# A change to a kernel

A Trainium2 kernel in raw Bass. Each change is traced through the code before it is run; then its result is given, and at the end why.

## The inputs

From the reference program:

~~~python
D_MODEL = 1024
BATCH = 1
SEQ = 1024
DEPTH = 1
CHUNK = 64
Q_BLOCK = 128
HEAD_DIM = 64
N_HEADS_FOX = 8
N_HEADS_DSA = 8
IDX_HEADS = 8
IDX_DIM = 64
TOPK_MAX = 256
ROPE_THETA = 10000.0
N_GROUPS = 4
EXPERTS_PER_GROUP = 8
N_EXPERTS = N_GROUPS * EXPERTS_PER_GROUP
TOP_K_INNER = 2
D_EXPERT = 512
EPS = 1e-6
W_FOX = N_HEADS_FOX * HEAD_DIM
W_DSA = N_HEADS_DSA * HEAD_DIM
IN_SPLITS = (W_FOX, W_FOX, W_FOX, N_HEADS_FOX,
             W_DSA, HEAD_DIM, HEAD_DIM,
             IDX_HEADS * IDX_DIM, IDX_DIM, IDX_HEADS,
             D_MODEL, D_MODEL)
IN_COLS = 3 * W_FOX + N_HEADS_FOX + W_DSA + 2 * HEAD_DIM + IDX_HEADS * IDX_DIM + IDX_DIM + IDX_HEADS + 2 * D_MODEL
POOL_WINDOWS = (2, 4, 8, 16)
POOL_GROUPS = len(POOL_WINDOWS)
POOL_WIDTH = D_MODEL // 2
POOL_GROUP_DIM = POOL_WIDTH // POOL_GROUPS
RNN_WIDTH = D_MODEL
RNN_HEADS = 16
RNN_HEAD_DIM = RNN_WIDTH // RNN_HEADS
RNN_CONV = 4
LRU_C = 8.0
D_FF = 3 * D_MODEL
FFN_CONV = 3
PLE_DIM = 256
N_BRANCH = 2
def setup_inputs(seed=0):
    out = dict(first_inputs(seed))
    for name, value in second_inputs(seed + 1).items():
        if name != "x":
            out[name + "_2"] = value
    return out
def setup_inputs(seed=0):
    import zlib
    import numpy as np
    out = dict(_drawn_inputs(seed))
    spreads = {}
    factors = {'norm1_g': 4.293,
     'b_gate': 8.0,
     'qn_fox': 8.0,
     'kn_fox': 8.0,
     'qn_dsa': 8.0,
     'kn_dsa': 8.0,
     'router_b_grp': 33.189,
     'router_b_exp': 30.842,
     'b_rg_gates_2': 21.748,
     'ffn_conv_b_2': 5.176,
     'g_ple_gate_2': 8.0,
     'g_ple_post_2': 3.818,
     'norm2_g': 3.838,
     'g_mix_pre_2': 2.877,
     'g_mix_post_2': 3.319,
     'pool_scale_2': 3.786,
     'g_ffn_post_2': 3.512}
    for name, (base, spread) in spreads.items():
        noise = np.random.default_rng([zlib.crc32(name.encode()), seed]).standard_normal(out[name].shape)
        drawn = base * np.exp(spread * noise) if base else spread * noise
        out[name] = __import__('jax').numpy.asarray(drawn.astype(out[name].dtype))
    for name, factor in factors.items():
        out[name] = (out[name] * factor).astype(out[name].dtype)
    return out
~~~

## The kernel

This version passes the check below. Parts that the changes do not touch are left out, as marked.

~~~python
from contextlib import ExitStack
import numpy as np
import concourse.bass as bass
from concourse import mybir
F32 = mybir.dt.float32
F32R = mybir.dt.float32r
BF16 = mybir.dt.bfloat16
I32 = mybir.dt.int32
ACT = mybir.ActivationFunctionType
ALU = mybir.AluOpType
AX = mybir.AxisListType
ds = bass.ds
P = 128
D = 1024
T = 1024
KD = D // P
NB = T // P
HALF = 512
# ... lines 19 to 24 left out
N_GRP, N_EXP, PER_GRP = 4, 32, 8
FE = 512
D_FF = 3072
POOL_WINDOWS = (2, 4, 8, 16)
LRU_C = 8.0
SLOTS = (2 * T + N_EXP * (P - 1)) // P
# ... lines 31 to 39 left out
class Chain:
# ... lines 41 to 49 left out
    def enter(self, i, per):
        self.off, self.start, self.per = i * per, self.n, per
    def leave(self, count):
        assert self.n - self.start == self.per, (self.n - self.start, self.per)
        self.n, self.off = self.start + self.per * count, 0
# ... lines 55 to 68 left out
        _at += _n
# ... lines 70 to 76 stand in the diff
for _name, _n in ITEMS:
    N0[_name] = _at
# ... lines 79 to 83 left out
def program(nc, A, out):
    alloc = nc.alloc_sbuf_tensor_at
    sems, suffix = {}, ""
    def S(name):
        if name not in sems:
            sems[name] = nc.alloc_semaphore(name=name + suffix)
        return sems[name]
# ... lines 91 to 100 left out
    o_bh, o_bl, o_c = o_b, o_b + 32768, o_b + 65536
# ... lines 102 to 105 left out
    Ah = alloc("Ah", [P, KD, T], F32R, offset=o_ah)
    Al = alloc("Al", [P, KD, T], F32R, offset=o_al)
    Bh = alloc("Bh", [P, KD, T], F32R, offset=o_bh)
    Bl = alloc("Bl", [P, KD, T], F32R, offset=o_bl)
    C = alloc("C", [P, KD, T], F32, offset=o_c)
    TT = alloc("TT", [P, 4, T], F32, offset=o_t)
    def small(name, shape, dt=F32):
        n = int(np.prod(shape[1:])) * (2 if dt == BF16 else 4)
        return alloc(name, shape, dt, offset=place((n + 31) // 32 * 32))
    ident = small("ident", [P, P])
# ... lines 116 to 132 left out
    def vec(name, j=0, n=1):
        return VEC[:, VCOL[name] + j:VCOL[name] + j + n]
# ... lines 135 to 166 left out
    R = lambda name, shape, off, dt=F32: alloc(name, shape, dt, offset=o_bh + 4096 + off)
# ... lines 168 to 183 left out
    rLf = R("rLf", [SLOTS + 1, P], 11296)
# ... lines 185 to 189 left out
    WTOK = small("WTOK", [P, 2, NB])
# ... lines 191 to 210 left out
    G12 = alloc("G12", [P, 2, NB, D], F32, offset=o_bl)
    RG = alloc("RG", [P, KD, T], F32, offset=o_bh)
    UP = alloc("UP", [P, 4, T], F32, offset=o_bl)
# ... lines 214 to 220 stand in the diff
    BG = alloc("BG", [P, KD, T], F32, offset=o_bl)
    PR = alloc("PR", [P, NB, 256], F32, offset=o_bl + 16384)
    pTh = alloc("pTh", [P, 2, T], F32R, offset=o_bl)
    pTl = alloc("pTl", [P, 2, T], F32R, offset=o_bl + 8192)
    assert at <= 229344, at
    acc = [nc.alloc_psum_tensor(f"acc{i}", [P, T], F32) for i in range(2)]
    XX = nc.alloc_psum_tensor("XX", [P, T], F32)
    X = [XX[:, i * HALF:(i + 1) * HALF] for i in range(2)]
    Y = nc.alloc_psum_tensor("Y", [P, T], F32)
    dram = lambda name, shape, dt=F32: nc.dram_tensor(name, shape, dt).ap()
# ... lines 231 to 236 left out
    ys = dram("ys", [2 * T, D])
# ... lines 238 to 243 left out
    w_lo, w_used = S("w_lo"), S("w_used")
    acc_free = [S("acc_free0"), S("acc_free1")]
# ... lines 246 to 250 left out
    W2 = A["w_in_2"][0].rearrange("(k p) n -> p k n", p=P)
# ... lines 252 to 258 left out
    landed = {}
# ... lines 260 to 266 left out
    block = stage.enter_context(nc.Block())
    chains = {}
    def chain(e, name):
        if name not in chains:
            chains[name] = Chain(e, S(f"{name}_step"))
        chains[name].e = e
        return chains[name]
    taken = [0, 0]
    def take(r):
        taken[r] += 1
        return taken[r] - 1 or None
    def product_run(pe, n0, n, ih, il, k=KD, k0=0):
        with pe.Fori(0, n // 2) as i:
            for r in range(2):
                product(pe, n0 + 2 * i + r, r, ih, il, k, k0, free=i + taken[r])
        taken[0] += n // 2
        taken[1] += n // 2
    def load(sp, n, r, src, k=KD, m=P, first=False, part=0):
        if not first:
            sp.wait_ge(w_lo, n - 1)
        sp.dma_start(wraw[:, r, 0:k, part:part + m], src).then_inc(w_land[r], 16)
    def load_run(sp, n0, n, src_of, k=KD):
        with sp.Fori(0, n // 2) as i:
            for r in range(2):
                load(sp, n0 + 2 * i + r, r, src_of(2 * i + r), k)
    def split(pool, n, r, land, k=KD, m=P, first=False):
        ch = chain(pool, "pool")
# ... lines 294 to 300 left out
    def split_run(pool, n0, n, k=KD):
        ch = chain(pool, "pool")
# ... lines 303 to 307 left out
    def product(pe, n, r, ih, il, k=KD, k0=0, m=P, free=None, ready=None, after=None, ahead=None):
# ... lines 309 to 324 left out
        last.then_inc(w_used, 1)
        if after is not None:
            after(k - 1)
    def ada_load(sp, dst, q, k, landed_sem):
        sp.dma_start(dst, A["ada_w"][0, k * P:(k + 1) * P, q * D:(q + 1) * D]).then_inc(landed_sem, 16)
# ... lines 330 to 341 left out
    def _(pool):
        ch = chain(pool, "pool")
# ... lines 344 to 351 left out
        ch(pool.affine_select(out=causb[:], in_=causb[:], compare_op=ALU.is_ge, fill=NEG, base=0,
# ... lines 353 to 359 stand in the diff
            sp.dma_start(xrows[:, b, :], A["x"][0, b * P:(b + 1) * P, :]).then_inc(S("x_in"), 16)
        for t, tile in enumerate(VECTORS):
            for name, n in tile:
                r0 = VCOL[name] - t * P
                if n == 1:
                    for h in range(2):
                        sp.dma_start(vrows[r0:r0 + 1, t, h * HD:(h + 1) * HD], A[name]).then_inc(S("vec_in"), 16)
# ... lines 367 to 369 left out
        sp.dma_start(fb[:], A["b_fgt"].broadcast_to([P, NH])).then_inc(S("vec_in"), 16)
        sp.dma_start(posi[:], A["positions"].broadcast_to([P, T])).then_inc(S("pos_in"), 16)
# ... lines 372 to 376 left out
        for n in range(2):
            load(sp, n, n, W1[:, :, C_IQ + n * P:C_IQ + (n + 1) * P], first=True)
        sp.wait_ge(S("xT_done"), 8)
# ... lines 380 to 390 stand in the diff
            if free is not None:
                pe.wait_ge(acc_free[m % 2], free)
            for b in range(NB):
                last = pe.transpose(acc[m % 2][:, b * P:(b + 1) * P], xrows[:, b, m * P:(m + 1) * P], ident[:])
            last.then_inc(S("xT_ps"), 1)
# ... lines 396 to 404 stand in the diff
            act.sem_inc(acc_free[m % 2], 1)
            act.sem_inc(S("xT_done"), 1)
# ... lines 407 to 417 stand in the diff
                dve.wait_ge(S(f"m_land{k}"), 16 * (q + 1))
                ada_rows(dve, ch, TT[:, 2 + q, :], adaraw[:, k, :], k)
            dve.sem_inc(S("ada_sum"), 1)
# ... lines 421 to 427 stand in the diff
        def _(act):
            ch = chain(act, "act")
# ... lines 430 to 438 left out
        def _(pe):
            if not on_pe:
                pe.wait_ge(S(tag + "_sum"), KD)
            for m in range(KD if on_pe else 1):
                if on_pe:
                    pe.wait_ge(S(tag + "_sq"), m + 1)
                add_mean(pe, tmp[:, m % 2 if on_pe else 2, :], m == 0, m == KD - 1 or not on_pe,
                         tag + ("_sum" if on_pe else "_mean"))
# ... lines 447 to 457 left out
    def add_mean(pe, squares, first, last, done):
        for h in range(2):
            ins = pe.matmul(Y[:, h * HALF:(h + 1) * HALF], meanD[:], squares[:, h * HALF:(h + 1) * HALF],
                            start=first, stop=last)
        ins.then_inc(S(done), 1)
    def root(act, tag, r, mean_done):
        ch = chain(act, "act")
        act.wait_ge(S(mean_done[0]), mean_done[1])
        ch(act.activation(r, Y[:], ACT.Ln, bias=eps[:]))
        ch(act.activation(r, r, ACT.Exp, scale=-0.5))
        act.sem_inc(S(tag + "_root"), 1)
    def newton_step(dve, ch, tag, r, t):
        dve.wait_ge(S(tag + "_root"), 1)
        ch(dve.scalar_tensor_tensor(t, r, -0.5, r, ALU.mult, ALU.mult))
        ch(dve.scalar_tensor_tensor(t, Y[:], EPS, t, ALU.add, ALU.mult))
        ch(dve.scalar_tensor_tensor(r, t, 1.5, r, ALU.add, ALU.mult))
# ... lines 474 to 517 left out
    def _(pe):
        for q in range(2):
            ada_columns(pe, TT[:, 2 + q, :], X[1][:, (1 - q) * 8:(1 - q) * 8 + 8], q + 1)
# ... lines 521 to 534 left out
    row = lambda t, j: t[:, ds(j, 1), :].rearrange("p a n -> p (a n)")
# ... lines 536 to 579 left out
    def _(pool):
        for n in range(Q0 + 12):
            split(pool, n, n % 2, landed[n], m=HD + 16 if n == 5 else P, first=n < 2)
# ... lines 583 to 653 left out
        ch = chain(act, "act")
# ... lines 655 to 777 left out
        ch = chain(dve, "dve")
# ... lines 779 to 800 left out
        z, e, l, t, fz, before = (FZ[:, k, :, :] for k in (0, 1, 2, 3, 4, 5))
# ... lines 802 to 980 left out
        ch = chain(dve, "dve")
# ... lines 982 to 1024 left out
    def _(act):
        ch = chain(act, "act")
# ... lines 1027 to 1058 left out
        for j in range(8):
            src = OF if j < 4 else OD
            act.activation(Ah[:, j, :], src[:, j % 4, :], ACT.Copy).then_inc(S("o_hi"), 1)
    @block.vector
    def _(dve):
        ch = chain(dve, "dve")
        for j in range(8):
            dve.wait_ge(S("o_hi"), 8 if j == 4 else j + 1)
            src = OF if j < 4 else OD
            ch(dve.tensor_tensor(Al[:, j, :], src[:, j % 4, :], Ah[:, j, :].bitcast(F32), ALU.subtract))
            dve.sem_inc(S("o_lo"), 1)
    @block.sync
    def _(sp):
# ... lines 1072 to 1080 left out
        sp.wait_ge(S("o_lo"), 8)
        for m in range(2):
            gate_pair(m, m)
        with sp.Fori(1, 4) as i:
            for r in range(2):
                weights(2 * i + r)
                sp.wait_ge(S("merged"), 2 * i + r - 1)
# ... lines 1088 to 1091 left out
    def _(pool):
        split_run(pool, N0["proj"], 16, k=4)
# ... lines 1094 to 1107 stand in the diff
        with dve.Fori(0, 4) as i:
            ch.enter(i, 8)
            for r in range(2):
                m = 2 * i + r
                dve.wait_ge(S(f"gate_in{r}"), i * 32 + 32)
                for g in range(2):
                    dve.wait_ge(w_used, 2 * m + N0["proj"] + g + 1)
                    ch(dve.tensor_tensor(TT[:, 2 * r + g, :], TT[:, 2 * r + g, :], acc[g][:], ALU.mult))
                    dve.sem_inc(acc_free[g], 1)
# ... lines 1117 to 1120 left out
                dve.sem_inc(S("merged"), 1)
            ch.leave(4)
        dve.wait_ge(S("x0T_in"), 16)
        for m in range(KD):
            dve.wait_ge(w_used, N0["wout"] + m + 1)
            ch(dve.scalar_tensor_tensor(C[:, m, :], acc[m % 2][:], MOD[:, 16 + m:17 + m], C[:, m, :],
                                        ALU.mult, ALU.add))
            dve.sem_inc(acc_free[m % 2], 1)
            dve.sem_inc(S("x1_done"), 1)
    @block.scalar
    def _(act):
        ch = chain(act, "act")
        with act.Fori(0, 4) as i:
            for r in range(2):
                m = 2 * i + r
                act.wait_ge(S("merge_sum"), m + 1)
                act.activation(row(Bh, m), TT[:, 2 * r, :], ACT.Copy).then_inc(S("merge_hi"), 1)
    @block.sync
    def _(sp):
# ... lines 1140 to 1142 left out
        sp.wait_ge(w_used, N0["wout"] + 8)
        sp.dma_start(rw[:, :, 0:N_GRP], A["router_w_grp"][0].rearrange("(k p) n -> p k n", p=P)).then_inc(S("rt_in"), 16)
        sp.dma_start(rw[:, :, N_GRP:], A["router_w_exp"][0].rearrange("(k p) n -> p k n", p=P)).then_inc(S("rt_in"), 16)
        sp.dma_start(rbias[:, 0:N_GRP], A["router_b_grp"].broadcast_to([P, N_GRP])).then_inc(S("rt_in"), 16)
        sp.dma_start(rbias[:, N_GRP:], A["router_b_exp"].broadcast_to([P, N_EXP])).then_inc(S("rt_in"), 16)
        sp.dma_start(rI[:], A["from_end"].broadcast_to([P, N_EXP])).then_inc(S("rt_in"), 16)
        sp.dma_start(rTk[:], A["result_row"]).then_inc(S("rt_in"), 16)
    def squares_after_merge(act, m):
        if m == 0:
            act.wait_ge(S("merged"), 8)
# ... lines 1153 to 1155 left out
    def _(dve):
        ch = chain(dve, "dve")
        dve.wait_ge(S("rt_in"), 16 * 6)
        ch(dve.tensor_copy(rwh[:], rw[:]))
        ch(dve.tensor_tensor(rwl[:], rw[:], rwh[:].bitcast(F32), ALU.subtract))
        dve.sem_inc(S("rt_split"), 1)
# ... lines 1162 to 1165 left out
    def _(sp):
        sp.dma_start(rZ[:], A["no_row"].broadcast_to([SLOTS + 1, P])).then_inc(S("none_in"), 16)
# ... lines 1168 to 1174 left out
    @block.gpsimd
# ... lines 1176 to 1182 stand in the diff
                                        rTk[:, k, b:b + 1], None).then_inc(S("scattered"), 16)
    @block.tensor
    def _(pe):
# ... lines 1186 to 1199 left out
        for b in range(NB):
            pe.wait_ge(acc_free[b % 2], take(b % 2))
# ... lines 1202 to 1205 left out
        for b in range(NB + 1):
            o = Y[:, HALF + b * N_EXP:HALF + (b + 1) * N_EXP]
            if b < NB:
# ... lines 1209 to 1217 stand in the diff
        act.wait_ge(S("logits"), 1)
        ch(act.activation(rLT[:], Y[0:LOGITS, :], ACT.Copy))
        act.sem_inc(S("logits"), 1)
        for b in range(NB):
            act.wait_ge(S("h2_turned"), b + 1)
            ch(act.activation(hrow[:, b, :], acc[b % 2][:], ACT.Copy))
            act.sem_inc(acc_free[b % 2], 1)
# ... lines 1225 to 1230 left out
    def _(dve):
        ch = chain(dve, "dve")
# ... lines 1233 to 1261 left out
        ch(dve.tensor_reduce(gw, grp, AX.X, ALU.add))
        ch(dve.tensor_scalar(norm, p2, 1.0, None, ALU.add))
# ... lines 1264 to 1270 stand in the diff
        for j in range(T // P):
            ch(dve.scalar_tensor_tensor(taken_by, number, float(j * P), taken_by, ALU.is_gt, ALU.add))
        ch(dve.tensor_tensor_scan(after, taken_by, taken_by, 0.0, ALU.add, ALU.bypass))
# ... lines 1274 to 1280 left out
        for k, o in enumerate((rO1, rO2)):
# ... lines 1282 to 1310 stand in the diff
    @block.sync
    def _(sp):
# ... lines 1313 to 1322 left out
        for q in range(5, UPS):
# ... lines 1324 to 1330 stand in the diff
            e = expert(s + 1)
# ... lines 1332 to 1346 left out
        sp.dma_start(RG[:], tiles(x1T)).then_inc(S("x1T_in"), 16)
# ... lines 1348 to 1472 left out
        slot(end, last=True)
        result(end)
        act.wait_ge(S("ys_free"), n + 1)
        act.sem_inc(S("experts_done"), 1)
    @block.vector
    def _(dve):
# ... lines 1479 to 1502 left out
        def slot(s, first=False, last=False):
# ... lines 1504 to 1517 left out
            dve.tensor_tensor(HTl[:], Y[:, 0:HALF].rearrange("p (m n) -> p m n", m=4), HTh[:].bitcast(F32),
                              ALU.subtract).then_inc(S("h_lo"), 1)
        end = last_slot(dve)
        slot(0, first=True)
        with dve.Fori(1, end) as s:
# ... lines 1523 to 1530 stand in the diff
    stage = ExitStack()
# ... lines 1532 to 1542 stand in the diff
        for m in range(KD):
            sp.wait_ge(S("x2_done"), m + 1)
            sp.dma_start(x2T[m * P:(m + 1) * P, :], C[:, m, :]).then_inc(S("x2T_st"), 16)
        sp.dma_start(pfix[:].rearrange("p g n -> p (g n)"), A["pool_fix"].broadcast_to([P, 64])).then_inc(S("fix_in"), 16)
        sp.wait_ge(S("bd_zero"), 1)
        for g in range(2):
            for h in range(2):
                sp.dma_start(bdr[h * HD:(h + 1) * HD, g, :, h * HD:(h + 1) * HD],
                             A["w_rg_gates_2"][0, g].rearrange("(j h) i o -> h i j o", h=2)[h])\
# ... lines 1552 to 1558 stand in the diff
        for j in range(4):
            split(pool, N0["pool"] + j, j % 2, landed[N0["pool"] + j])
            if j == 1:
# ... lines 1562 to 1569 stand in the diff
            if m >= 2:
                pe.wait_ge(S("x2_done"), m - 1)
            for b in range(NB):
                last = pe.transpose(turn_banks[m % 2][:, b * P:(b + 1) * P], G12[:, 0, b, m * P:(m + 1) * P], ident[:])
            last.then_inc(S("y_turned"), 1)
# ... lines 1575 to 1587 stand in the diff
        act.preload_act_table_set(LN_EXP)
# ... lines 1589 to 1607 stand in the diff
                dve.wait_ge(S("y_turned"), m + 1)
                ch(dve.scalar_tensor_tensor(C[:, m, :], turn_banks[m % 2][:], MOD[:, 40 + m:41 + m], RG[:, m, :],
                                            ALU.mult, ALU.add))
# ... lines 1611 to 1621 stand in the diff
            pe.wait_ge(S("xc_lo"), j + 1)
            pe.wait_ge(S("bd_split"), j + 1)
            pe.wait_ge(S("ri"), j + 1)
            for g in range(2):
                for h in range(2):
# ... lines 1627 to 1629 left out
                    pe.matmul(o, bdh[:, g, :], Bh[:, 1, cols], start=False, stop=False)
                    last = pe.matmul(o, bdl[:, g, :], Bh[:, 0, cols], start=False, stop=True)
            last.then_inc(S("rg_ps"), 1)
# ... lines 1633 to 1647 stand in the diff
        act.sem_inc(S("lru_ln"), 1)
        for r in range(2):
            act.sem_inc(S(f"gates2_st{r}"), 16)
        act.sem_inc(S("ri"), 1)
        def gate_tile(j, r):
            act.wait_ge(S("gate_raw"), 2 * j + r + 1)
            ch(act.activation(TT[:, 2 + r, :], TT[:, 2 + r, :], ACT.Sigmoid))
            act.dma_start(gates2[ds(j * 2 * P + r * P, P), :], TT[:, 2 + r, :]).then_inc(S(f"gates2_st{r}"), 16)
# ... lines 1656 to 1677 left out
            act.sem_inc(S("mult"), 1)
# ... lines 1679 to 1686 left out
        for j in range(KD):
            act.wait_ge(S("rg_raw"), j + 1)
            ch(act.activation(TT[:, j % 2, :], TT[:, j % 2, :], ACT.Gelu_apprx_tanh))
# ... lines 1690 to 1697 stand in the diff
        lam = vec("lru_lambda_2", 0, 8)
# ... lines 1699 to 1726 stand in the diff
        ch(dve.tensor_scalar(z, z, 1e-30, None, ALU.max))
# ... lines 1728 to 1735 left out
        def low(j):
# ... lines 1737 to 1741 left out
            ch(dve.tensor_tensor(Bh[:, 1, :], row(C, j), Bh[:, 0, :].bitcast(F32), ALU.subtract))
            dve.sem_inc(S("xc_lo"), 1)
# ... lines 1744 to 1750 stand in the diff
            gate_raw(j, 0)
# ... lines 1752 to 1769 left out
        with dve.Fori(0, 7) as j:
            ch.enter(j, 11)
# ... lines 1772 to 1807 stand in the diff
        def gate_pair(m, r):
            for g in range(2):
# ... lines 1810 to 1816 stand in the diff
            gate_pair(m, m)
        with sp.Fori(1, 4) as i:
            for r in range(2):
                weights(2 * i + r)
                sp.wait_ge(S("merged"), 2 * i + r - 1)
                gate_pair(2 * i + r, r)
        load_run(sp, N0["wo"], 8, lambda m: WO[:, :, ds(m * P, P)])
        sp.wait_ge(w_used, N0["mix"] + 16)
        sp.wait_ge(S("x2T_st"), 16 * KD)
# ... lines 1826 to 1833 stand in the diff
            for r in range(2):
                split(pool, N0["mix"] + 2 * i + r, r, i * 16 + landed[N0["mix"] + r], (4, 8)[r])
            ch.leave(8)
# ... lines 1837 to 1854 stand in the diff
        with dve.Fori(0, 4) as i:
            ch.enter(i, 8)
            for r in range(2):
                m = 2 * i + r
                dve.wait_ge(S(f"gate_in{r}"), i * 32 + 32)
                for g in range(2):
                    dve.wait_ge(w_used, 2 * m + N0["mix"] + g + 1)
                    ch(dve.tensor_tensor(TT[:, 2 * r + g, :], TT[:, 2 * r + g, :], acc[g][:], ALU.mult))
                    dve.sem_inc(acc_free[g], 1)
# ... lines 1864 to 1867 left out
                dve.sem_inc(S("merged"), 1)
            ch.leave(4)
    @block.scalar
    def _(act):
        ch = chain(act, "act")
        with act.Fori(0, 4) as i:
            for r in range(2):
                m = 2 * i + r
                act.wait_ge(S("merge_sum"), m + 1)
                act.activation(row(Ah, m), TT[:, 2 * r, :], ACT.Copy).then_inc(S("merge_hi"), 1)
    def after_product(tag, n0, gain, residual_in, stored, result, *split):
        def copied(act, m):
            act.wait_ge(w_used, n0 + m + 1)
            ch = chain(act, "act")
            ch(act.activation(C[:, m, :], acc[m % 2][:], ACT.Copy))
            act.sem_inc(acc_free[m % 2], 1)
# ... lines 1884 to 1898 left out
        def _(sp):
            next_weights(sp)
            for m in range(KD):
                sp.wait_ge(S(tag + "_added"), m + 1)
                sp.dma_start(result[m * P:(m + 1) * P, :], C[:, m, :]).then_inc(S(stored), 16)
# ... lines 1904 to 1910 left out
    def _(act):
        for m in range(KD):
            act.wait_ge(S("n4_added"), m + 1)
            split_rows("n5", m, act=act, gain=gain5)
            if m >= 2:
                act.wait_ge(S("n5_sum"), m - 1)
            act.activation(TT[:, m % 2, :], C[:, m, :], ACT.Square).then_inc(S("n5_sq"), 1)
        root(act, "n5", R5, ("n5_sum", KD))
    @block.tensor
    def _(pe):
        def after(j):
            pe.wait_ge(S("n5_sq"), j + 1)
            add_mean(pe, TT[:, j % 2, :], j == 0, j == KD - 1, "n5_sum")
        product(pe, N0["ffn0"], 0, Ah, Al, free=take(0), ready=(S("n5_lo"), 0), after=after)
    CH = D_FF // D
    for c in range(CH):
        n0 = N0[f"ffn{c}"]
        @block.sync
        def _(sp):
            with sp.Fori(0 if c else 1, 8) as j:
                for r in range(2):
                    load(sp, n0 + 2 * j + r, r, WUP[:, :, ds(j * P + (c * D + r * D_FF), P)])
            load_run(sp, n0 + 16, 8, lambda m: WDN[:, c * KD:(c + 1) * KD, ds(m * P, P)])
        @block.gpsimd
        def _(pool):
            split_run(pool, n0, 24)
        @block.tensor
        def _(pe):
            if c == 0:
                product(pe, n0 + 1, 1, Ah, Al, free=take(1))
# ... lines 1941 to 1948 stand in the diff
            if c == 0:
                newton_step(dve, ch, "n5", R5, TT[:, 2, :])
            with dve.Fori(0, 4) as i:
                ch.enter(i, 14)
                for r in range(2):
                    j = 2 * i + r
                    g, u = TT[:, 2 * r, :], TT[:, 1, :]
                    dve.wait_ge(w_used, 2 * j + n0 + 1)
                    ch(dve.tensor_tensor(u, acc[0][:], R5, ALU.mult))
                    dve.sem_inc(acc_free[0], 1)
# ... lines 1959 to 1965 left out
                    dve.wait_ge(w_used, 2 * j + n0 + 2)
                    ch(dve.tensor_tensor(u, acc[1][:], R5, ALU.mult))
                    dve.sem_inc(acc_free[1], 1)
# ... lines 1969 to 1973 left out
                    dve.sem_inc(S("hid_lo"), 1)
# ... lines 1975 to 2017 left out
    def _(sp):
        sp.wait_ge(w_used, N0["ffn2"] + 24)
        sp.dma_start(RG[:], tiles(x3T)).then_inc(S("x3T_in"), 16)
        sp.dma_start(PR[:], A["p_2"][0, 0].rearrange("(b p) n -> p b n", p=P)).then_inc(S("p_in"), 16)
# ... lines 2022 to 2026 left out
    def _(pe):
        pe.wait_ge(S("p_in"), 16)
        for k in range(2):
            pe.wait_ge(acc_free[k], take(k))
            for b in range(NB):
                last = pe.transpose(acc[k][:, b * P:(b + 1) * P], PR[:, b, k * P:(k + 1) * P], ident[:])
            last.then_inc(S("p_turned"), 1)
    mean_square("n7", C, TT, lambda act, m: act.wait_ge(S("n6_added"), m + 1), on_pe=True)
    @block.scalar
    def _(act):
        for k in range(2):
            act.wait_ge(S("p_turned"), k + 1)
            act.activation(pTh[:, k, :], acc[k][:], ACT.Copy).then_inc(S("p_hi"), 1)
    @block.vector
    def _(dve):
        ch = chain(dve, "dve")
        for k in range(2):
            dve.wait_ge(S("p_hi"), k + 1)
            ch(dve.tensor_tensor(pTl[:, k, :], acc[k][:], pTh[:, k, :].bitcast(F32), ALU.subtract))
            dve.sem_inc(acc_free[k], 1)
            dve.sem_inc(S("p_lo"), 1)
# ... lines 2048 to 2050 left out
    def _(sp):
        load_run(sp, N0["plep"] + 2, 6, lambda m: WPP[:, :, ds(m * P + 2 * P, P)], k=2)
        load_run(sp, N0["pleg"], 8, lambda m: WPG[:, :, ds(m * P, P)])
        sp.wait_ge(S("n6_added"), KD)
        sp.wait_ge(S("x4T_st"), 16 * KD)
        sp.dma_start(RG[:], tiles(x4T)).then_inc(S("x4T_in"), 16)
    @block.gpsimd
    def _(pool):
        split_run(pool, N0["plep"], 8, k=2)
        split_run(pool, N0["pleg"], 8)
    @block.tensor
    def _(pe):
        pe.wait_ge(S("p_lo"), 2)
        product_run(pe, N0["plep"], 8, pTh, pTl, 2)
# ... lines 2065 to 2068 left out
        ch = chain(act, "act")
# ... lines 2070 to 2073 left out
    def _(pe):
        pe.wait_ge(S("n7_lo"), KD)
        product_run(pe, N0["pleg"], 8, Ah, Al)
# ... lines 2077 to 2091 left out
        ch = chain(dve, "dve")
# ... lines 2093 to 2101 left out
    def _(pe):
        pe.wait_ge(S("result"), 1)
        for b in range(NB):
            pe.wait_ge(acc_free[b % 2], take(b % 2))
            for m in range(KD):
                last = pe.transpose(acc[b % 2][:, m * P:(m + 1) * P], C[:, m, b * P:(b + 1) * P], ident[:])
            last.then_inc(S("out_turned"), 1)
    @block.sync
    def _(sp):
        for b in range(NB):
            sp.wait_ge(S("out_row"), b + 1)
            sp.dma_start(out[0, b * P:(b + 1) * P, :], AF[:, b, :]).then_inc(S("out_st"), 16)
        sp.wait_ge(S("out_st"), 16 * NB)
# ... lines 2115 to 2146 left out
~~~

## The check

Each version is built for the chip and then run in the instruction-level simulator with its race detector on. The run must end, and the outputs must be finite and agree with the reference within bounds. A version can fail by a data race, a semaphore race, a deadlock, NaN or inf, wrong values, a read of memory that it has not written, or a refusal by the build. The simulator fills memory that was never written with NaN and refuses most reads of bytes that still belong to an earlier tile.

## Change 1, to the kernel above

~~~diff
--- before.py
+++ after.py
@@ -70,7 +70,7 @@
 C_FQ, C_FK, C_FV, C_FL, C_DQ, C_DK, C_DV, C_IQ, C_IK, C_IW, C_G = (
     0, 512, 1024, 1536, 1544, 2056, 2120, 2184, 2696, 2760, 2768)
 ITEMS = [("iq", 4), ("keys", 1), ("dviwfl", 1), ("gates", 16), ("fv", 4), ("qkd", 12), ("proj", 16), ("wout", 8),
-         ("pool", 4), ("rx", 8), ("g2", 16), ("rg", 8), ("poolw", 4), ("mix", 16), ("wo", 8),
+         ("pool", 4), ("rx", 8), ("g2", 16), ("rg", 4), ("pw_rg", 8), ("mix", 16), ("wo", 8),
          ("ffn0", 24), ("ffn1", 24), ("ffn2", 24), ("plep", 8), ("pleg", 8)]
 N0 = {}
 _at = 0
@@ -214,7 +214,7 @@
     bdr = alloc("bdr", [P, 2, 8, P], F32, offset=o_bl + 16384)
     bdh = alloc("bdh", [P, 2, P], F32R, offset=o_bl + 24576)
     bdl = alloc("bdl", [P, 2, P], F32R, offset=o_bl + 25600)
-    R3 = alloc("R3", [P, T], F32, offset=o_bl + 28672)
+    R3 = RG[:, 7, :]
     Bl2 = alloc("Bl2", [P, 4, T], F32R, offset=o_bl + 16384)
     Cl = alloc("Cl", [P, KD, T], F32R, offset=o_c)
     AF = alloc("AF", [P, KD, T], F32, offset=o_ah)
@@ -353,7 +353,7 @@
                               pattern=[[-1, P]], channel_multiplier=1))
         ch(pool.affine_select(out=strict[:], in_=strict[:], compare_op=ALU.is_gt, fill=0.0, base=0,
                               pattern=[[1, P]], channel_multiplier=-1))
-        pool.sem_inc(S("consts"), 1)
+        pool.sem_inc(S("setup"), 1)
     @block.sync
     def _(sp):
         for b in range(NB):
@@ -380,11 +380,11 @@
         sp.dma_start(tiles(x0T), C[:]).then_inc(S("x0T_st"), 16)
     @block.tensor
     def _(pe):
-        pe.wait_ge(S("consts"), 1)
+        pe.wait_ge(S("setup"), 1)
         pe.wait_ge(S("vec_in"), 16 * N_VEC)
         for t, n in enumerate(VROWS):
             last = pe.transpose(X[0][:, t * P:t * P + n], vrows[0:n, t, :], ident[0:n, 0:n])
-        last.then_inc(S("vecT"), 1)
+        last.then_inc(S("setup"), 1)
         pe.wait_ge(S("x_in"), 16 * NB)
         for m in range(KD):
             free = take(m % 2)
@@ -396,9 +396,9 @@
     @block.scalar
     def _(act):
         ch = chain(act, "act")
-        act.wait_ge(S("vecs"), 1)
+        act.wait_ge(S("setup"), 3)
         ch(act.activation(cact[:, 0, :], vec("c", 0, 8), ACT.Sigmoid))
-        act.sem_inc(S("csig"), 1)
+        act.sem_inc(S("setup"), 1)
         for m in range(KD):
             act.wait_ge(S("xT_ps"), m + 1)
             ch(act.activation(C[:, m, :], acc[m % 2][:], ACT.Copy))
@@ -407,11 +407,11 @@
     @block.vector
     def _(dve):
         ch = chain(dve, "dve")
-        dve.wait_ge(S("vecT"), 1)
+        dve.wait_ge(S("setup"), 2)
         for t, n in enumerate(VROWS):
             ch(dve.tensor_copy(VEC[:, t * P:t * P + n], X[0][:, t * P:t * P + n]))
-        dve.sem_inc(S("vecs"), 1)
-        dve.wait_ge(S("csig"), 1)
+        dve.sem_inc(S("setup"), 1)
+        dve.wait_ge(S("setup"), 4)
         ch(dve.tensor_tensor(cact[:, 1, :], cact[:, 0, :], vec("c", 0, 8), ALU.mult))
         for q in range(2):
             for k in range(KD):
@@ -421,7 +421,6 @@
         dve.wait_ge(S("ada_cols"), 2)
         ch(dve.tensor_tensor(MOD[:, 0:16], X[1][:, 0:16], vec("ada_b", 0, 16), ALU.add))
         ch(dve.scalar_tensor_tensor(gm[:, 0, :], MOD[:, 8:16], 1.0, vec("norm1_g", 0, 8), ALU.add, ALU.mult))
-        dve.sem_inc(S("gm1"), 1)
     LN_EXP = "natural_log_exp_and_others"
     def mean_square(tag, src, tmp, wait, summed=0, on_pe=False):
         @block.scalar
@@ -1094,14 +1093,16 @@
         split_run(pool, N0["wout"], 8)
     @block.tensor
     def _(pe):
-        pe.wait_ge(S("o_lo"), 8)
-        with pe.Fori(0, 8) as m:
+        for r in range(2):
+            product(pe, N0["proj"] + r, r, Ah, Al, 4, 4 * r, free=take(r), ready=(S("o_lo"), 4 * r))
+        with pe.Fori(0, 7) as m:
             for r in range(2):
-                product(pe, 2 * m + N0["proj"] + r, r, Ah, Al, 4, 4 * r, free=m + taken[r])
-        taken[0] += 8
-        taken[1] += 8
-        pe.wait_ge(S("merged"), 8)
-        product_run(pe, N0["wout"], 8, Bh, Bl)
+                product(pe, 2 * m + N0["proj"] + 2 + r, r, Ah, Al, 4, 4 * r, free=m + taken[r])
+        taken[0] += 7
+        taken[1] += 7
+        product(pe, N0["wout"], 0, Bh, Bl, free=take(0), ready=(S("merged"), 0))
+        product(pe, N0["wout"] + 1, 1, Bh, Bl, free=take(1))
+        product_run(pe, N0["wout"] + 2, 6, Bh, Bl)
     @block.vector
     def _(dve):
         ch = chain(dve, "dve")
@@ -1176,7 +1177,7 @@
     def _(pool):
         pool.wait_ge(S("none_st"), 16)
         pool.wait_ge(S("rt_in"), 16 * 6)
-        pool.wait_ge(S("placed"), 1)
+        pool.wait_ge(S("routed"), 2)
         for k in range(2):
             for b in range(NB):
                 pool.indirect_dma_start(slotlist, bass.IndirectOffsetOnAxis(ap=POS[:, k, b:b + 1], axis=0),
@@ -1209,9 +1210,9 @@
                 last = pe.matmul(o, strict[:], rOb[:, b, :], start=True, stop=(b == 0))
             for c in range(b):
                 last = pe.matmul(o, onesb[:], rOb[:, c, :], start=(b == NB and c == 0), stop=(c == b - 1))
-        last.then_inc(S("ranks"), 1)
-        pe.wait_ge(S("list_f"), 1)
-        pe.transpose(X[0][:, 0:SLOTS + 1], rLf[:], ident[0:SLOTS + 1, 0:SLOTS + 1]).then_inc(S("list_turned"), 1)
+        last.then_inc(S("routed"), 1)
+        pe.wait_ge(S("routed"), 4)
+        pe.transpose(X[0][:, 0:SLOTS + 1], rLf[:], ident[0:SLOTS + 1, 0:SLOTS + 1]).then_inc(S("routed"), 1)
     @block.scalar
     def _(act):
         ch = chain(act, "act")
@@ -1264,7 +1265,7 @@
         ch(dve.tensor_tensor(norm, norm, gw, ALU.mult))
         ch(dve.reciprocal(WTOK[:, 0, :], norm))
         ch(dve.tensor_tensor(WTOK[:, 1, :], WTOK[:, 0, :], p2, ALU.mult))
-        dve.wait_ge(S("ranks"), 1)
+        dve.wait_ge(S("routed"), 1)
         number, taken_by, after, before = (rNt[:, k, :] for k in range(4))
         ch(dve.tensor_copy(number, Y[:, HALF + NB * N_EXP:HALF + (NB + 1) * N_EXP]))
         ch(dve.memset(taken_by, 0.0))
@@ -1282,29 +1283,29 @@
             ch(dve.tensor_tensor(rT[:], o[:], rK[:], ALU.mult))
             ch(dve.tensor_reduce(top, rT[:], AX.X, ALU.add))
             ch(dve.tensor_copy(POS[:, k, :], top))
-        dve.sem_inc(S("placed"), 1)
+        dve.sem_inc(S("routed"), 1)
         for s in range(SLOTS + 1):
             ch(dve.tensor_scalar(number, after, float(s), None, ALU.is_le, ALU.add, accum_out=rSi[:, s:s + 1]))
         ch(dve.tensor_scalar(rSi[:], rSi[:], float(N_EXP - 1), None, ALU.min))
         ch(dve.tensor_copy(SLOTE[:], rSi[:]))
-        dve.sem_inc(S("slots"), 1)
+        dve.sem_inc(S("routed"), 1)
         dve.wait_ge(S("list_in"), 16)
         ch(dve.tensor_copy(rLf[:], rLi[:]))
-        dve.sem_inc(S("list_f"), 1)
-        dve.wait_ge(S("list_turned"), 1)
+        dve.sem_inc(S("routed"), 1)
+        dve.wait_ge(S("routed"), 5)
         ch(dve.tensor_copy(DST[:], X[0][:, 0:SLOTS + 1]))
         ch(dve.tensor_scalar(rSi[:], X[0][:, 0:SLOTS + 1], 0.5, -0.25, ALU.mult, ALU.add))
         ch(dve.tensor_scalar(rSi[:], rSi[:], ROUND, None, ALU.add))
         ch(dve.tensor_scalar(rSi[:], rSi[:], ROUND, None, ALU.subtract))
         ch(dve.tensor_copy(IDX[:], rSi[:]))
         ch(dve.memset(Xs[:], 0.0))
-        dve.sem_inc(S("idx_in"), 1)
+        dve.sem_inc(S("routed"), 1)
     EW1 = A["exp_w1"].rearrange("l e (k p) n -> (l e k) p n", p=P)
     EW3 = A["exp_w3"].rearrange("l e (k p) n -> (l e k) p n", p=P)
     EW2 = A["exp_w2"].rearrange("l e (k p) n -> (l e k) p n", p=P)
     piece = lambda t, i: t[ds(i, 1)].rearrange("a p n -> p (a n)")
     def slot_count(e):
-        e.wait_ge(S("slots"), 1)
+        e.wait_ge(S("routed"), 3)
         return e.value_load(NSL[0:1, 0:1], min_val=2 * T // P, max_val=SLOTS)
     def last_slot(e):
         return e.value_load(NSL[0:1, 1:2], min_val=2 * T // P - 1, max_val=SLOTS - 1)
@@ -1324,7 +1325,7 @@
             up_piece(e, q)
         for q in range(UPS, PIECES):
             down_piece(e, q)
-        sp.wait_ge(S("idx_in"), 1)
+        sp.wait_ge(S("routed"), 6)
         for q in range(5):
             up_piece(e, q)
         def up_after(s):
@@ -1523,8 +1524,25 @@
             slot(s)
         slot(end, last=True)
         place(end)
+    def sum_rows(dve, b):
+        ch = chain(dve, "dve")
+        dve.wait_ge(S(f"y_in{b}"), 16)
+        ch(dve.tensor_scalar(G12[:, 0, b, :], G12[:, 0, b, :], WTOK[:, 0, b:b + 1], None, ALU.mult))
+        ch(dve.scalar_tensor_tensor(G12[:, 0, b, :], G12[:, 1, b, :], WTOK[:, 1, b:b + 1], G12[:, 0, b, :],
+                                    ALU.mult, ALU.add))
+        dve.sem_inc(S("y_sum"), 1)
+    @block.sync
+    def _(sp):
+        sp.wait_ge(S("experts_done"), 1)
+        for b in range(NB):
+            sp.dma_start(G12[:, :, b, :], ys[2 * b * P:2 * (b + 1) * P, :].rearrange("(p k) n -> p k n", k=2))\
+              .then_inc(S(f"y_in{b}"), 16)
+    @block.vector
+    def _(dve):
+        for b in range(3):
+            sum_rows(dve, b)
     stage.close()
-    lasting = [n for n in sems if n.startswith(("w_", "acc_free")) or n in ("x1T_in", "act_step", "dve_step", "pool_step")]
+    lasting = [n for n in sems if n.startswith(("w_", "acc_free", "y_in")) or n in ("x1T_in", "y_sum", "act_step", "dve_step", "pool_step")]
     nc.clear_and_free_semaphores([sems[n] for n in sems if n not in lasting])
     nc.all_engine_barrier()
     sems, suffix = {n: sems[n] for n in lasting}, "_b2"
@@ -1532,11 +1550,13 @@
     block = stage.enter_context(nc.Block())
     turn_banks = (acc[1], XX)
     gain3 = lambda m: vec("g_mix_pre_2", m)
+    def raw_out(act, g):
+        act.wait_ge(w_used, N0["pool"] + g + 1)
+        chain(act, "act")(act.activation(UP[:, g, :], acc[g % 2][:], ACT.Copy))
+        act.sem_inc(acc_free[g % 2], 1)
+        act.sem_inc(S("u_out"), 1)
     @block.sync
     def _(sp):
-        for b in range(NB):
-            sp.dma_start(G12[:, :, b, :], ys[2 * b * P:2 * (b + 1) * P, :].rearrange("(p k) n -> p k n", k=2))\
-              .then_inc(S(f"y_in{b}"), 16)
         in2 = lambda c0: lambda j: W2[:, :, ds(j * P + c0, P)]
         for j in range(4):
             load(sp, N0["pool"] + j, j % 2, W2[:, :, j * P:(j + 1) * P])
@@ -1552,7 +1572,11 @@
                   .then_inc(S("bd_in"), 16)
         load_run(sp, N0["rx"], 8, in2(512))
         load_run(sp, N0["g2"], 16, in2(2560))
-        load_run(sp, N0["rg"], 8, in2(1536))
+        load_run(sp, N0["rg"], 4, in2(1536))
+        for g in range(4):
+            n = N0["pw_rg"] + 2 * g
+            load(sp, n, 0, A["pool_w_2"][0, g].rearrange("p (a n) -> p a n", a=1), k=1)
+            load(sp, n + 1, 1, W2[:, :, 1536 + (4 + g) * P:1536 + (5 + g) * P])
     @block.gpsimd
     def _(pool):
         ch = chain(pool, "pool")
@@ -1562,8 +1586,12 @@
                 pool.wait_ge(S("y_turned"), KD)
                 ch(pool.memset(bdr[:], 0.0))
                 pool.sem_inc(S("bd_zero"), 1)
-        for name, n in (("rx", 8), ("g2", 16), ("rg", 8)):
+        for name, n in (("rx", 8), ("g2", 16), ("rg", 4)):
             split_run(pool, N0[name], n)
+        for g in range(4):
+            for r in range(2):
+                n = N0["pw_rg"] + 2 * g + r
+                split(pool, n, r, landed[n], (1, KD)[r])
     @block.tensor
     def _(pe):
         def turn(m):
@@ -1575,13 +1603,13 @@
         def ahead(j):
             if j + 2 < KD:
                 turn(j + 2)
-        def after(j):
-            pe.wait_ge(S("n3_sq"), j + 1)
-            add_mean(pe, TT[:, j % 2, :], j == 0, j == KD - 1, "n3_sum")
         pe.wait_ge(S("y_sum"), NB)
         turn(0)
         turn(1)
-        product(pe, N0["pool"], 0, Ah, Al, free=take(0), ready=(S("n3_lo"), 0), ahead=ahead, after=after)
+        product(pe, N0["pool"], 0, Ah, Al, free=take(0), ready=(S("n3_lo"), 0), ahead=ahead)
+        product(pe, N0["pool"] + 1, 1, Ah, Al, free=take(1))
+        pe.wait_ge(S("n3_sum"), KD)
+        add_mean(pe, TT[:, 2, :], True, True, "n3_mean")
     @block.scalar
     def _(act):
         ch = chain(act, "act")
@@ -1589,19 +1617,20 @@
         for m in range(KD):
             act.wait_ge(S("x2_done"), m + 1)
             split_rows("n3", m, act=act, gain=gain3)
+        for m in range(KD):
             if m >= 2:
                 act.wait_ge(S("n3_sum"), m - 1)
             act.activation(TT[:, m % 2, :], C[:, m, :], ACT.Square).then_inc(S("n3_sq"), 1)
-        root(act, "n3", R3[:], ("n3_sum", KD))
+        for g in range(2):
+            raw_out(act, g)
+        root(act, "n3", R3, ("n3_mean", 1))
+        for g in range(2, 4):
+            raw_out(act, g)
     @block.vector
     def _(dve):
         ch = chain(dve, "dve")
-        for b in range(NB):
-            dve.wait_ge(S(f"y_in{b}"), 16)
-            ch(dve.tensor_scalar(G12[:, 0, b, :], G12[:, 0, b, :], WTOK[:, 0, b:b + 1], None, ALU.mult))
-            ch(dve.scalar_tensor_tensor(G12[:, 0, b, :], G12[:, 1, b, :], WTOK[:, 1, b:b + 1], G12[:, 0, b, :],
-                                        ALU.mult, ALU.add))
-            dve.sem_inc(S("y_sum"), 1)
+        for b in range(3, NB):
+            sum_rows(dve, b)
         dve.wait_ge(S("x1T_in"), 16)
         for m in range(KD + 1):
             if m < KD:
@@ -1611,11 +1640,17 @@
                 dve.sem_inc(S("x2_done"), 1)
             if m:
                 split_rows("n3", m - 1, dve=dve, gain=gain3)
-        newton_step(dve, ch, "n3", R3[:], TT[:, 3, :])
+        for m in range(KD):
+            dve.wait_ge(S("n3_sq"), m + 1)
+            if m == 0:
+                ch(dve.tensor_copy(TT[:, 2, :], TT[:, 0, :]))
+            else:
+                ch(dve.tensor_tensor(TT[:, 2, :], TT[:, 2, :], TT[:, m % 2, :], ALU.add))
+            dve.sem_inc(S("n3_sum"), 1)
+        newton_step(dve, ch, "n3", R3, TT[:, 3, :])
     RZ, IN_, LG = RG[:, 2, :], RG[:, 3, :], RG[:, 4, :]
     @block.tensor
     def _(pe):
-        product(pe, N0["pool"] + 1, 1, Ah, Al, free=take(1))
         product_run(pe, N0["pool"] + 2, 10, Ah, Al)
         with pe.Fori(0, 8) as j:
             product(pe, 2 * j + N0["g2"], 0, Ah, Al, free=j + taken[0])
@@ -1633,15 +1668,15 @@
             product(pe, 2 * j + N0["g2"] + 1, 1, Ah, Al, free=j + taken[1])
         taken[0] += 8
         taken[1] += 8
-        product_run(pe, N0["rg"], 8, Ah, Al)
+        product_run(pe, N0["rg"], 4, Ah, Al)
+        for g in range(4):
+            n = N0["pw_rg"] + 2 * g
+            pe.wait_ge(S("d_lo"), g + 1)
+            product(pe, n, 0, Bl2, Bl, 1, g, free=take(0))
+            product(pe, n + 1, 1, Ah, Al, free=take(1))
     @block.scalar
     def _(act):
         ch = chain(act, "act")
-        for g in range(4):
-            act.wait_ge(w_used, N0["pool"] + g + 1)
-            ch(act.activation(UP[:, g, :], acc[g % 2][:], ACT.Copy))
-            act.sem_inc(acc_free[g % 2], 1)
-            act.sem_inc(S("u_out"), 1)
         act.wait_ge(S("lru_abs"), 1)
         ch(act.activation(sp8[:, 1, :], sp8[:, 0, :], ACT.Exp, scale=-1.0))
         ch(act.activation(sp8[:, 2, :], sp8[:, 1, :], ACT.Ln, bias=1.0))
@@ -1690,8 +1725,9 @@
             act.sem_inc(S("rg_out"), 1)
             act.wait_ge(S("lru_out"), j + 1)
             act.activation(Bh[:, j, :], C[:, j, :], ACT.Copy).then_inc(S("lru_hi"), 1)
-        for g in range(4):
-            act.activation(Ah[:, g, :], UP[:, g, :], ACT.Copy).then_inc(S("d_hi"), 1)
+            if j < 4:
+                act.wait_ge(S("pooled"), j + 1)
+                act.activation(Bl2[:, j, :], UP[:, j, :], ACT.Copy).then_inc(S("d_hi"), 1)
     @block.vector
     def _(dve):
         ch = chain(dve, "dve")
@@ -1699,28 +1735,28 @@
         z, e, l = (sp8[:, k, :] for k in range(3))
         ch(dve.scalar_tensor_tensor(z, lam, -1.0, lam, ALU.mult, ALU.max))
         dve.sem_inc(S("lru_abs"), 1)
-        dve.wait_ge(S("fix_in"), 16)
-        for g, w in enumerate(POOL_WINDOWS):
+        def pooled(g, w):
             dve.wait_ge(S("u_out"), g + 1)
-            ch(dve.tensor_tensor(UP[:, g, :], UP[:, g, :], R3[:], ALU.mult))
-            s, d, k = UP[:, g, :], 1, 0
+            ch(dve.tensor_tensor(UP[:, g, :], UP[:, g, :], R3, ALU.mult))
+            s, d, k = UP[:, g, :], 1, 2
             while d < w:
                 ch(dve.tensor_copy(TT[:, k, 0:d], s[:, 0:d]))
                 ch(dve.tensor_tensor(TT[:, k, d:], s[:, d:], s[:, 0:T - d], ALU.add))
-                s, d, k = TT[:, k, :], 2 * d, 1 - k
+                s, d, k = TT[:, k, :], 2 * d, 5 - k
             ch(dve.tensor_scalar(s, s, 1.0 / w, None, ALU.mult))
             ch(dve.tensor_tensor(s[:, 0:16], s[:, 0:16], pfix[:, g, :], ALU.mult))
             ch(dve.tensor_tensor(UP[:, g, :], s, UP[:, g, :], ALU.subtract))
-            for j in range(2 * g, 2 * g + 2):
-                r = j % 2
-                dve.wait_ge(w_used, N0["rx"] + j + 1)
-                x, u = C[:, j, :], TT[:, 2 + r, :]
-                ch(dve.tensor_tensor(u, acc[r][:], R3[:], ALU.mult))
-                dve.sem_inc(acc_free[r], 1)
-                ch(dve.tensor_scalar(x, u, vec("conv_w_2", j + 24), vec("conv_b_2", j), ALU.mult, ALU.add))
-                for back in range(1, 4):
-                    ch(dve.scalar_tensor_tensor(x[:, back:], u[:, 0:T - back], vec("conv_w_2", j + 8 * (3 - back)),
-                                                x[:, back:], ALU.mult, ALU.add))
+            dve.sem_inc(S("pooled"), 1)
+        for j in range(8):
+            r = j % 2
+            dve.wait_ge(w_used, N0["rx"] + j + 1)
+            x, u = C[:, j, :], TT[:, 2 + r, :]
+            ch(dve.tensor_tensor(u, acc[r][:], R3, ALU.mult))
+            dve.sem_inc(acc_free[r], 1)
+            ch(dve.tensor_scalar(x, u, vec("conv_w_2", j + 24), vec("conv_b_2", j), ALU.mult, ALU.add))
+            for back in range(1, 4):
+                ch(dve.scalar_tensor_tensor(x[:, back:], u[:, 0:T - back], vec("conv_w_2", j + 8 * (3 - back)),
+                                            x[:, back:], ALU.mult, ALU.add))
         dve.sem_inc(S("xc"), 1)
         dve.wait_ge(S("lru_ln"), 1)
         ch(dve.tensor_scalar(z, e, 1.0, 1.0, ALU.add, ALU.subtract))
@@ -1744,7 +1780,7 @@
         def gate_raw(j, r):
             dve.wait_ge(w_used, 2 * j + N0["g2"] + r + 1)
             dve.wait_ge(S(f"gates2_st{r}"), j * 16 + 16)
-            ch(dve.tensor_tensor(TT[:, 2 + r, :], acc[r][:], R3[:], ALU.mult))
+            ch(dve.tensor_tensor(TT[:, 2 + r, :], acc[r][:], R3, ALU.mult))
             dve.sem_inc(acc_free[r], 1)
             dve.sem_inc(S("gate_raw"), 1)
         def tile(j, last):
@@ -1772,36 +1808,37 @@
             tile(j, False)
             ch.leave(7)
         tile(7, True)
-        with dve.Fori(0, 4) as i:
-            ch.enter(i, 6)
-            for r in range(2):
-                j = 2 * i + r
-                dve.wait_ge(w_used, j + N0["rg"] + 1)
-                ch(dve.tensor_tensor(TT[:, r, :], acc[r][:], R3[:], ALU.mult))
-                dve.sem_inc(acc_free[r], 1)
-                dve.sem_inc(S("rg_raw"), 1)
-                dve.wait_ge(S("rg_out"), j + 1)
-                ch(dve.tensor_tensor(row(C, j), row(C, j), TT[:, r, :], ALU.mult))
-                dve.sem_inc(S("lru_out"), 1)
-                dve.wait_ge(S("lru_hi"), j + 1)
-                ch(dve.tensor_tensor(row(Cl, j), row(C, j), row(Bh, j).bitcast(F32), ALU.subtract))
-                dve.sem_inc(S("lru_lo"), 1)
-            ch.leave(4)
-        for g in range(4):
-            dve.wait_ge(S("d_hi"), g + 1)
-            ch(dve.tensor_tensor(Al[:, g, :], UP[:, g, :], Ah[:, g, :].bitcast(F32), ALU.subtract))
-            dve.sem_inc(S("d_lo"), 1)
-        for g in range(4):
-            dve.wait_ge(w_used, N0["poolw"] + g + 1)
-            ch(dve.tensor_scalar(TT[:, g % 2, :], acc[g % 2][:], vec("pool_scale_2", g), None, ALU.mult))
-            dve.sem_inc(acc_free[g % 2], 1)
-            ch(dve.tensor_copy(Bl[:, g, :], TT[:, g % 2, :]))
-            ch(dve.tensor_tensor(Bl2[:, g, :], TT[:, g % 2, :], Bl[:, g, :].bitcast(F32), ALU.subtract))
-            dve.sem_inc(S("py_lo"), 1)
+        dve.wait_ge(S("fix_in"), 16)
+        for r in range(2):
+            dve.wait_ge(S(f"gates2_st{r}"), 16 * 9)
+        for j in range(KD):
+            g = j - 4
+            if g >= 0:
+                dve.wait_ge(w_used, N0["pw_rg"] + 2 * g + 1)
+                ch(dve.tensor_scalar(TT[:, 2, :], acc[0][:], vec("pool_scale_2", g), None, ALU.mult))
+                dve.sem_inc(acc_free[0], 1)
+                ch(dve.tensor_copy(Bl[:, g, :], TT[:, 2, :]))
+                ch(dve.tensor_tensor(Bl2[:, g, :], TT[:, 2, :], Bl[:, g, :].bitcast(F32), ALU.subtract))
+                dve.sem_inc(S("py_lo"), 1)
+            n, r = (N0["rg"] + j, j % 2) if j < 4 else (N0["pw_rg"] + 2 * g + 1, 1)
+            u = TT[:, j % 2, :]
+            dve.wait_ge(w_used, n + 1)
+            ch(dve.tensor_tensor(u, acc[r][:], R3, ALU.mult))
+            dve.sem_inc(acc_free[r], 1)
+            dve.sem_inc(S("rg_raw"), 1)
+            dve.wait_ge(S("rg_out"), j + 1)
+            ch(dve.tensor_tensor(C[:, j, :], C[:, j, :], u, ALU.mult))
+            dve.sem_inc(S("lru_out"), 1)
+            dve.wait_ge(S("lru_hi"), j + 1)
+            ch(dve.tensor_tensor(Cl[:, j, :], C[:, j, :], Bh[:, j, :].bitcast(F32), ALU.subtract))
+            dve.sem_inc(S("lru_lo"), 1)
+            if j < 4:
+                pooled(j, POOL_WINDOWS[j])
+                dve.wait_ge(S("d_hi"), j + 1)
+                ch(dve.tensor_tensor(Bl[:, j, :], UP[:, j, :], Bl2[:, j, :].bitcast(F32), ALU.subtract))
+                dve.sem_inc(S("d_lo"), 1)
     @block.sync
     def _(sp):
-        for g in range(4):
-            load(sp, N0["poolw"] + g, g % 2, A["pool_w_2"][0, g].rearrange("p (a n) -> p a n", a=1), k=1)
         def weights(m):
             load(sp, 2 * m + N0["mix"], 0, WPO[:, :, ds(m * P, P)], k=4)
             load(sp, 2 * m + N0["mix"] + 1, 1, WRO[:, :, ds(m * P, P)])
@@ -1810,7 +1847,7 @@
                 sp.dma_start(TT[:, 2 * r + g, :], gates2[ds(m * P + g * D, P), :]).then_inc(S(f"gate_in{r}"), 16)
         for m in range(2):
             weights(m)
-        sp.wait_ge(S("py_lo"), 4)
+        sp.wait_ge(S("lru_lo"), KD)
         for r in range(2):
             sp.wait_ge(S(f"gates2_st{r}"), 16 * 9)
         for m in range(2):
@@ -1826,8 +1863,6 @@
         sp.dma_start(RG[:], tiles(x2T)).then_inc(S("x2T_in"), 16)
     @block.gpsimd
     def _(pool):
-        for g in range(4):
-            split(pool, N0["poolw"] + g, g % 2, landed[N0["poolw"] + g], k=1)
         ch = chain(pool, "pool")
         with pool.Fori(0, 8) as i:
             ch.enter(i, 2)
@@ -1837,18 +1872,17 @@
         split_run(pool, N0["wo"], 8)
     @block.tensor
     def _(pe):
-        for g in range(4):
-            pe.wait_ge(S("d_lo"), g + 1)
-            product(pe, N0["poolw"] + g, g % 2, Ah, Al, 1, g, free=take(g % 2))
         pe.wait_ge(S("py_lo"), 4)
-        pe.wait_ge(S("lru_lo"), KD)
-        with pe.Fori(0, 8) as m:
-            product(pe, 2 * m + N0["mix"], 0, Bl, Bl2, 4, free=m + taken[0])
-            product(pe, 2 * m + N0["mix"] + 1, 1, Bh, Cl, free=m + taken[1])
-        taken[0] += 8
-        taken[1] += 8
-        pe.wait_ge(S("merged"), 8)
-        product_run(pe, N0["wo"], 8, Ah, Al)
+        product(pe, N0["mix"], 0, Bl, Bl2, 4, free=take(0))
+        product(pe, N0["mix"] + 1, 1, Bh, Cl, free=take(1), ready=(S("lru_lo"), 0))
+        with pe.Fori(0, 7) as m:
+            product(pe, 2 * m + N0["mix"] + 2, 0, Bl, Bl2, 4, free=m + taken[0])
+            product(pe, 2 * m + N0["mix"] + 3, 1, Bh, Cl, free=m + taken[1])
+        taken[0] += 7
+        taken[1] += 7
+        product(pe, N0["wo"], 0, Ah, Al, free=take(0), ready=(S("merged"), 0))
+        product(pe, N0["wo"] + 1, 1, Ah, Al, free=take(1))
+        product_run(pe, N0["wo"] + 2, 6, Ah, Al)
     @block.vector
     def _(dve):
         ch = chain(dve, "dve")
@@ -1941,8 +1975,9 @@
                 product_run(pe, n0 + 2, 14, Ah, Al)
             else:
                 product_run(pe, n0, 16, Ah, Al)
-            pe.wait_ge(S("hid_lo"), 8 * c + 8)
-            product_run(pe, n0 + 16, 8, Bh, Bl)
+            product(pe, n0 + 16, 0, Bh, Bl, free=take(0), ready=(S("hid_lo"), 8 * c))
+            product(pe, n0 + 17, 1, Bh, Bl, free=take(1))
+            product_run(pe, n0 + 18, 6, Bh, Bl)
         @block.vector
         def _(dve):
             ch = chain(dve, "dve")
~~~

### Trace

1. Hunks in order.
- ITEMS: `rg` 8→4, `poolw` 4 replaced by `pw_rg` 8.
- `R3` becomes `RG[:, 7, :]`.
- `consts/vecT/vecs/csig` merge into `setup`; `gm1` is dropped.
- proj and wout products are peeled, with `ready=`.
- `placed/ranks/slots/list_f/list_turned/idx_in` merge into `routed`.
- The `ys` loads and three `sum_rows` move before the barrier; `y_in*` and `y_sum` become lasting.
- n3 squares are summed on DVE into `TT[:, 2]`; `raw_out` moves earlier.
- Pool windows move after the LRU. d lives in Bl2 (hi) and Bl (lo).
- pool_w products interleave with rg 4..7.
- mix, wo and ffn-down products are peeled.

2. Item numbering. Old 8+4 = 12 and new 4+8 = 12, so `N0["mix"]` is unchanged. The sizes before `pool` sum to 4+1+1+16+4+12+16+8 = 62, so `pool` and `pw_rg` (62+4+8+16+4 = 94) are even. `pw_rg+2g` uses r=0 and the next r=1, in load, split and product alike. Columns `1536 + (4+g)*P` are rg tiles 4..7. The build of `landed` is left out.

3. `setup`. Pool makes 1. PE waits 1 and makes 2. DVE waits 2 and makes 3. ACT waits 3 and makes 4. DVE waits 4. Each increment follows a wait on the previous value, so no two incrementers compete. Waiters of the old names or of `gm1` in left-out lines cannot be seen.

4. `routed`. PE's rank matmul gives 1. DVE waits 1 and gives 2 (placed), 3 (slots) and, after `list_in`, 4. PE waits 4 and gives 5. DVE waits 5 and gives 6. Pool waits 2, `slot_count` waits 3, sp waits 6. Every threshold is met by one increment only, and `list_in` needs the pool scatter, which needs only 2. No cycle.

5. proj peel. `take(r)` returns the old `taken[r]`, the value the old loop used at m=0. The loop then uses m+taken with taken one higher, and 1+7 = 8. `ready=(o_lo, 4*r)` with k=4 should wait 4r+1..4r+4. If the index included k0, r=1 would ask above 8; `after(k - 1)` shows a local index, and the body is left out. Can acc[0] still be read by attention? `o_lo` 1 needs both ACT (`o_hi`) and DVE past their earlier program, so no. Product r=0 reads rows 0..3 only, while ACT writes rows 4..7.

6. wout, wo and ffn-down. `merged` reaches 8 and `hid_lo` reaches 8c+8, and the waits are at most those. The first product takes acc[0], already freed in the last gate or hidden step. DVE needs no later PE product to raise `merged`. Tile 1 relies on tile 0 having waited for all rows.

7. Early `ys` load. G12 is 65536 bytes from o_bl, so it covers Bl and C. Is an expert buffer there still live? sp waits `experts_done`, raised by ACT after `result(end)` and `act.wait_ge(S("ys_free"), n + 1)`, so the final rows are stored. The body of `place`, which DVE calls last as `place(end)`, is in left-out code, as are the placements of Xs and the expert weights; nothing printed shows an overlap. RG at o_bh is disjoint from G12.

8. Barrier. `y_in*` is kept by `startswith`, so loads in flight keep their semaphore. `y_sum` gets 3 before and 5 after, which is 8, and PE waits NB = 8. `dve_step` was already lasting. Stage one loses 3+1+5 = 9 semaphores and gains 8+1 = 9.

9. n3. ACT does all eight hi rows, then the squares. At m=2 it waits `n3_sum` 1, meaning TT[:,0] was copied; at m=7 it waits 6, meaning m=5 was added from TT[:,1]. DVE finishes at 8, and PE then does `add_mean` on TT[:,2], giving `n3_mean` 1. PE issues pool 0 and 1 first; ACT's `raw_out(0)` and `raw_out(1)` need w_used of just those. No cycle. Pool product 1 writes acc[1], also a turn bank; product 0 waited `n3_lo` 8, which DVE raises after reading turn 6.

10. `raw_out` writes UP over G12[:,0]. All turns precede product 0's last matmul on PE, and MATMULs complete in program order per the Trainium skill's TensorE page, so `w_used` covers them.

11. R3 in RG row 7. Its writer, `root`, waits `n3_mean`, after DVE read RG[:,7] for x2. Row 7 is also `Bh[:, 7, :]`. ACT writes that at j=7 after `lru_out` 8, which follows DVE's last `acc*R3`. xc uses rows 0 and 1, RZ/IN_/LG rows 2..4. The left-out middle of `tile` cannot be checked.

12. The moved `fix_in` wait. Rx tile 0 overwrites C[:,0] while the x2T store reads C; did `fix_in` order that? `w_used` for rx still depends on an rx weight load issued on SP after all eight stores, both over 128 partitions and hence 16 engines. The Trainium skill's DMA page says a later descriptor's completion guarantees earlier ones on that queue have finished reading. That is sufficient here, since C is only a source.

13. Pool after LRU. TT[:,2..3] were sources of the gates2 stores; DVE waits 16*9 = 144, which is 16 + 8*16. The window ping-pong is k=2, then 3, 2, 3. For w=16 the four sums land in 2,3,2,3, never reading the tile being written. `pfix` is read after `fix_in`.

14. d split. UP[:,j] and Bl[:,j] share bytes. ACT copies UP to Bl2 after `pooled` j+1; DVE waits `d_hi` j+1 and subtracts in place elementwise. Bl2 covers bdr, bdh and bdl, last used by the gate matmuls before `tile(7)` ends. The old R3 would have been hit there, but it has moved.

15. Interleave. j=0: `rg_raw` 1, `rg_out` 1, `lru_out` 1, `lru_hi` 1, `pooled` 1, `d_hi` 1, `d_lo` 1; ACT's order matches. PE, after rg 3, does pw 0 (`d_lo` 1) in acc[0], then rg 4 in acc[1]. DVE at j=4 waits `pw_rg+1`, frees acc[0], overwrites Bl and Bl2 row 0 (already consumed), then waits `pw_rg+2`. At j=7 the waits are `pw_rg+7` and `+8`. PE has issued both before it waits `py_lo` 4.

16. mix. sp now waits `lru_lo` 8, which follows `py_lo` 4 on DVE, so TT is idle before the gate loads. Mix 1 waits `lru_lo` row by row; the loop adds 7.

17. No printed line fails. The riskiest new access is the G12 load over Bl and C before the barrier, closed by `sp.wait_ge(S("experts_done"), 1)` as far as printed lines show; next is R3 in Bh row 7, closed by `act.wait_ge(S("lru_out"), j + 1)`. The forecast is a pass, with residual risk in left-out waiters and buffers.

Verdict before the run: it passes the check (chance of passing: 80 in 100).

### Result

The version passed the check. It also gave the right result on a Trainium2 chip.

## Why change 1 passed

A near version read memory that it had not written, or went out of bounds:

~~~text
RuntimeError: Attempt to read data for sbuf tensor NSL_134 (id: 91) accessed memory that's uninitialized
~~~

From that version to this one:

~~~diff
--- before.py
+++ after.py
@@ -1306,5 +1306,5 @@
     piece = lambda t, i: t[ds(i, 1)].rearrange("a p n -> p (a n)")
     def slot_count(e):
-        e.wait_ge(S("routed"), 1)
+        e.wait_ge(S("routed"), 3)
         return e.value_load(NSL[0:1, 0:1], min_val=2 * T // P, max_val=SLOTS)
     def last_slot(e):
~~~

Six old semaphores became one counter, `routed`, so a wait is right only if its number names the correct event. The place most easily broken is `slot_count`, which every caller passes before `e.value_load(NSL[0:1, 0:1], ...)`.

The printed increments run in one order. PE's rank matmul gives 1. DVE, after `dve.wait_ge(S("routed"), 1)`, gives 2 once `POS` is copied and 3 after `ch(dve.tensor_copy(SLOTE[:], rSi[:]))`. The later values 4, 5 and 6 chain on from there. So `e.wait_ge(S("routed"), 3)` holds the load until DVE has finished the slot work. In the kernel before the change, `S("slots")` with value 1 did that job alone.

The near version waits for 1. PE supplies that before DVE has even begun counting slots, so the load can run ahead of the write. The message names exactly that: `NSL` read while uninitialized. The instruction that writes `NSL` is not printed; that it sits before increment 3 is likely, from the old `slots` position and from this pass.

The deciding rule comes from the code: a threshold on a shared counter must be no lower than the first increment that follows the needed write. The run reported a pass in the simulator and a right result on the chip.

The trace in hindsight. Step 4 decided it: it runs `routed` from 1 to 6 and puts `slot_count` at 3, the value the near version lowered. It did not name `NSL` or say what a lower value would expose, and step 17 ranked the G12 load and R3 as riskiest instead. Recounted: 4+1+1+16+4+12+16+8 = 62, 62+4+8+16+4 = 94, and 3+1+5 = 9 semaphores against 8+1 = 9. Steps 3, 5, 7 and 11 leaned on left-out lines (old-name waiters, the `product` body, the body of `place`, the middle of `tile`). The pass settles those doubts for the simulator's check; the chip run showed a right result and does not by itself prove every ordering.

To carry over. When several one-shot semaphores are merged into one counter, list its increments in order and check that each wait's number is no lower than the first increment after the write it protects, including waits inside helpers such as `slot_count` that precede a register load.
